# A change to a kernel

A Trainium2 kernel in raw Bass. Each change is traced through the code before it is run; then its result is given, and at the end why.

## The inputs

From the reference program:

~~~python
D_MODEL = 1024
BATCH = 1
SEQ = 256
DEPTH = 1
M_HEADS = 4
M_HEAD_DIM = D_MODEL // (2 * M_HEADS)
M_CHUNK = 64
CONV_W = 4
A_HEADS = 8
A_KV_GROUPS = 2
A_HPG = A_HEADS // A_KV_GROUPS
A_HEAD_DIM = D_MODEL // (2 * A_HEADS)
CMP_BLOCK = 32
CMP_STRIDE = 16
SEL_BLOCK = 64
SEL_TOP_N = 16
WINDOW = 512
Q_BLOCK = 128
FORCED_BONUS = 1e3
NUM_BUCKETS = 32
MAX_DISTANCE = 128
N_EXPERTS = 32
TOP_K = 4
D_EXPERT = D_MODEL
SWIGLU_LIMIT = 7.0
SWIGLU_ALPHA = 1.702
EXPERT_ROWS = 128
EPS = 1e-6
D_MIX = M_HEADS * M_HEAD_DIM + A_HEADS * A_HEAD_DIM
SPLIT_SIZES = (
    M_HEADS * M_HEAD_DIM,
    M_HEADS * M_HEAD_DIM,
    M_HEADS * M_HEAD_DIM,
    M_HEADS * M_HEAD_DIM,
    M_HEADS,
    M_HEADS,
    A_HEADS * A_HEAD_DIM,
    A_KV_GROUPS * A_HEAD_DIM,
    A_KV_GROUPS * A_HEAD_DIM,
    A_KV_GROUPS * A_HEAD_DIM,
    A_KV_GROUPS * A_HEAD_DIM,
    A_KV_GROUPS * A_HEAD_DIM,
    A_KV_GROUPS * A_HEAD_DIM,
    A_HEADS * 3,
)
D_IN = sum(SPLIT_SIZES)
DEPTH_2 = 2
def setup_inputs(seed=0):
    out = dict(first_inputs(seed))
    for name, value in second_inputs(seed + 1).items():
        if name != "x":
            out[name + "_2"] = value
    return out
def setup_inputs(seed=0):
    import zlib
    import numpy as np
    out = dict(_drawn_inputs(seed))
    spreads = {}
    factors = {'g_post_ffn': 3.16,
     'pos_cmp_k': 8.0,
     'b_router': 3.717,
     'b_up': 8.0,
     'b_down': 8.0,
     'q_norm_g_2': 8.0,
     'k_norm_g_2': 7.055,
     'lambda_q1_2': 3.279,
     'subln_g_2': 4.251,
     'b_rg_2': 8.0,
     'b_ig_2': 8.0,
     'rec_norm_g_2': 3.858,
     'norm_ffn_g_2': 3.72}
    for name, (base, spread) in spreads.items():
        noise = np.random.default_rng([zlib.crc32(name.encode()), seed]).standard_normal(out[name].shape)
        drawn = base * np.exp(spread * noise) if base else spread * noise
        out[name] = __import__('jax').numpy.asarray(drawn.astype(out[name].dtype))
    for name, factor in factors.items():
        out[name] = (out[name] * factor).astype(out[name].dtype)
    return out
~~~

## The kernel

This version passes the check below. Parts that the changes do not touch are left out, as marked.

~~~python
import math
from contextlib import ExitStack
import numpy as np
import concourse.bass as bass
from concourse import mybir
F32 = mybir.dt.float32
I32 = mybir.dt.int32
ALU = mybir.AluOpType
ACT = mybir.ActivationFunctionType
AX_X = mybir.AxisListType.X
P = 128
D = 1024
CHUNKS = D // P
S = 256
# ... lines 15 to 26 left out
E = 32
TOPK = 4
CAP = 64
GROUPS = 128 // CAP
WIDE = 1024 // GROUPS
# ... lines 32 to 51 left out
CONST_COLS = dict(ident=128, flip=128, causal=128, before=128, pick=512, iota=GROUPS * CAP, column=OVER, rev=384, fwd=480,
# ... lines 53 to 66 left out
def constants():
# ... lines 68 to 73 left out
    put("ident", (i == j).astype(np.float32))
# ... lines 75 to 150 left out
placed listed list_turned table_ready biases_in gates_turned gates_t steps_v steps_a ada_used cmp_w_in rows_copied c_in c_turned params2_in params2_turned lam_in lam_exp lam_read lam_made lru_log""".split()
PASS_SEMS = """sel_ready hot_ready pg_ready bias_used u_free sig_ready act_ready gathered x_rows
scattered x_copied x_turned pg_turned pg_rows act_turned act_t y_rows acc_done steps clamped""".split()
# ... lines 154 to 174 left out
def build(nc, x, c, w_ada, b_ada, g_pre_mix, g_post_mix, g_pre_ffn, g_post_ffn, w_in, b_gates, conv_qk,
          w_cmp_k, w_cmp_v, pos_cmp_k, pos_cmp_v, rel_bias, w_out, w_router, b_router, w_up, b_up,
          w_down, b_down, meta_tokens_2, norm_mix_g_2, w_in_2, q_norm_g_2, k_norm_g_2, lambda_q1_2,
# ... lines 178 to 187 left out
    with ExitStack() as ctx:
# ... lines 189 to 194 left out
        pb = [ctx.enter_context(nc.psum_tensor(f"bank{i}", [P, 512], F32)) for i in range(8)]
# ... lines 196 to 206 left out
        C = {n: cst[:, a:a + w] for n, (a, w) in cat.items()}
# ... lines 208 to 238 left out
        xin = yT[:].rearrange("p k n -> p (k n)")[:, 0:TT * D].rearrange("p (t d) -> p t d", t=TT)
# ... lines 240 to 274 left out
        VS = b1("v_nsa", [P, 2, TT, P])
        VM = b1("v_mlstm", [P, TT, 512])
        metain = VM[0:META, :, :].rearrange("p t n -> p (t n)")
        SO = b1("sig_o", [P, 4, S])
        KC = b1("k_cmp", [P, 2, NCMP])
        VC = b1("v_cmp", [NCMP, 2, AD])
        idle_h = hT[:].rearrange("p k n -> p (k n)")
        idle_s = sq[:].rearrange("p k n -> p (k n)")
        DE = b1("decay", [P, 2, 384])
        DE4 = idle_s[:, 0:4 * 384].rearrange("p (h n) -> p h n", h=MH)
        PT = idle_h[:, 0:4 * 384].rearrange("p (b n) -> p b n", b=4)
        FL = idle_s[:, 1600:1600 + 2 * MH]
        ND = idle_s[:, 1632:1632 + 2 * MH]
        head_bank = lambda h: pb[(0, 5, 6, 7)[h]]
        YR = lambda h: yT[:, 4 + h, 0:S]
        PR01 = idle_s[:, 0:4 * 384].rearrange("p (b n) -> p b n", b=4)
        prob_rows = lambda pair, side: DE[:, side, :] if pair % 3 == 2 else PR01[:, 2 * (pair % 3) + side, :]
        CL = idle_s[:, 1792:1792 + 16 * NCMP].rearrange("p (a i) -> p a i", a=16)
        YG = idle_h[:, 0:TT * D].rearrange("p (t d) -> p t d", t=TT)
        X1 = idle_s[:, 0:TT * D].rearrange("p (t d) -> p t d", t=TT)
        CM = idle_s[:, 1536:1600].rearrange("p (a i) -> p a i", a=4)
        TR = idle_h[0:AH, 0:384]
        PTC = ZC[:].rearrange("p k n -> p (k n)")[0:NCMP, 0:8 * S].rearrange("p (h n) -> p h n", h=AH)
        NM = b1("neg_max", [P, 16, 2])
        SM = b1("prob_sum", [P, 16, 2])
        GN = b1("gain_sb", [CHUNKS, P])
        one.close()
        two = ExitStack()
        b2 = lambda name, shape, dt=F32: sb(name, shape, dt, two)
# ... lines 304 to 310 stand in the diff
        RW = b2("router_work", [P, 8, TT, E])
        RS = b2("router_stats", [P, 8, TT])
# ... lines 313 to 319 stand in the diff
        psel = b2("psel", [P, TT, CAP])
        spent = lambda name, n: cst[:, cat[name][0]:cat[name][0] + n]
        pg = spent("flip", TT * P).rearrange("p (t n) -> p t n", t=TT)
        hot = b2("hot", [2 * E, CAP])
        xrow = spent("pick", WIDE)
        three_tiles = spent("rev", WIDE + S)
        xe = three_tiles[:, 0:WIDE].rearrange("p (k n) -> p k n", k=CHUNKS)
        pgt = three_tiles[:, WIDE:WIDE + S]
        work = b2("pass_work", [P, 4, WIDE])
        gl, sg, ye = (work[:, i, :] for i in range(3))
        act_e = gl
        actT = work[:, 3, :].rearrange("p (c n) -> p c n", n=P)
        last_double = b2("anteroom_last", [P, DOUBLE])
        YC = last_double[:, SLOT:DOUBLE].rearrange("p (k n) -> p k n", k=CHUNKS)
        two.close()
        def slab_src(kind, j):
            if kind == "ada":
                return w_ada[0, :, 256 * j:256 * j + 256].rearrange("(k p) n -> p k n", p=P)
            if kind == "w_in":
                return w_in[0, :, W_IN_COLS[j]:W_IN_COLS[j] + 256].rearrange("(k p) n -> p k n", p=P)
            return w_out[0, :, 256 * j:256 * j + 256].rearrange("(k p) n -> p k n", p=P)
        PAIRS = 2 * AH // 2
        score_bank = lambda pair, side: pb[(0, 6)[pair % 2] + side]
        heads_of = lambda pair: (2 * (pair // 2), 2 * (pair // 2) + 1)
        MOD_AT = 400
        y_bank = lambda j, t: pb[j] if t == 0 or j < 3 else pb[0]
        y_at = lambda j, t: slice(S * t, S * t + S) if j < 3 else slice(0, S)
        def mod_bank(p):
            return 6 + p % 2 if p < 4 else 7
# ... lines 349 to 354 left out
        def sync_block1(sp):
            sp.dma_start(CR[:], c[0].rearrange("(r p) -> r p", p=P)).then_inc(s["c_in"], 16)
            at_ident = cat["ident"][0]
# ... lines 358 to 393 left out
        def gpsimd_block1(pool):
# ... lines 395 to 397 left out
            pool.memset(mean_d[:], 1.0 / D).then_inc(s["const_ready"], 1)
# ... lines 399 to 410 left out
            pool.dma_start(gain_rows, bass.AP(gain_dram, 0, [[0, P], [1, D]])).then_inc(s["gain_moved"], 16)
        def expert_columns(act):
            turned = pb[0][:, 0:WIDE].rearrange("p (c g n) -> p c g n", c=WIDE // P, g=GROUPS)
            for k in range(CHUNKS):
                ins = act.activation(xe[:, k, :], turned[:, k % (WIDE // P), k // (WIDE // P), :], ACT.Identity, bias=PAB[:, 0, k:k + 1], scale=PAB[:, 1, k:k + 1])
            return ins
        def scalar_block1(act):
            st = Steps(act, s["steps_a"])
            def root(summed, bank, done):
                act.wait_ge(s[summed], 1)
                act.activation(rstd[:, 0:S], bank[:, 0:S], ACT.Sqrt, bias=eps[:]).then_inc(s[done], 1)
# ... lines 422 to 425 left out
            for t in range(TT):
                for half in range(2):
                    act.activation(xT[:, 4 * half:4 * half + 4, P * t:P * t + P],
                                   pb[2 * t + half][:].rearrange("p (k n) -> p k n", k=4), ACT.Copy)
            act.activation(xT[:, :, S:T2], pb[5][:, 0:CHUNKS * META].rearrange("p (k n) -> p k n", k=CHUNKS), ACT.Copy)\
# ... lines 431 to 433 left out
            act.activation(TR, pb[5][0:AH, 0:384], ACT.Copy).then_inc(s["trel_copied"], 1)
# ... lines 435 to 442 left out
            for b in range(4):
                ins = act.activation(BQ[:, 2 * b:2 * b + 2, :], pb[b][:].rearrange("p (h n) -> p h n", h=2), ACT.Copy)
# ... lines 445 to 463 left out
            for j in range(4):
# ... lines 465 to 467 left out
                act.activation(ZC[:, 2 * j:2 * j + 2, 3:3 + S], pair(2 + j), ACT.Copy).then_inc(s["z_out"], 1)
            z_wait(6)
            act.activation(KCV[:], pair(6), ACT.Copy).then_inc(s["z_out"], 1)
            conv_sigmoid(0)
            z_wait(7)
            act.activation(QT[:, 0:2, :], pair(7), ACT.Copy, scale=AD ** -0.5).then_inc(s["z_out"], 1)
            z_wait(8)
            act.activation(QT[:, 2:4, :], pair(8), ACT.Copy, scale=AD ** -0.5).then_inc(s["z_out"], 1)
            conv_sigmoid(1)
            for br in range(2):
                z_wait(9 + br)
                bank = pb[(9 + br) % 4]
                for g in range(AG):
                    for half in range(2):
                        act.activation(KD[AD * half:AD * half + AD, 2 * br + g, :], bank[AD * g:AD * g + AD, 0:S], ACT.Copy)
                act.activation(VS[:, br, :, :], bank[:, S:2 * S].rearrange("p (t n) -> p t n", t=2), ACT.Copy)\
# ... lines 484 to 486 left out
            for half in range(2):
                act.activation(KC[AD * half:AD * half + AD, :, :], pb[5][0:AD, 0:AG * NCMP].rearrange("e (g j) -> e g j", g=AG), ACT.Copy)
            for g in range(AG):
                ins = act.activation(VC[:, g, :], pb[6][32 * g:32 * g + NCMP, 0:AD], ACT.Copy)
# ... lines 491 to 494 left out
            def value_rows(j):
                z_wait(11 + j)
                act.activation(VM[:, :, 256 * j:256 * j + 256], pair(11 + j), ACT.Copy).then_inc(s["z_out"], 1)
# ... lines 498 to 509 left out
            for g in range(4):
                ins = act.activation(PTC[:, 2 * g:2 * g + 2, :], pb[7][32 * g:32 * g + NCMP, :].rearrange("p (h n) -> p h n", h=2), ACT.Copy)
            ins.then_inc(s["cmp_pt"], 1)
            for j in range(2):
                z_wait(13 + j)
                act.activation(SO[:, 2 * j:2 * j + 2, :], pair(13 + j), ACT.Sigmoid).then_inc(s["z_out"], 1)
            def pair_exp(p):
                act.wait_ge(s["max_ready"], p + 1)
                for side in range(2):
                    u, rows = 2 * p + side, prob_rows(p, side)
                    act.activation(rows[:, 0:P], rows[:, 0:P], ACT.Exp, bias=NM[:, u, 0:1], scale=-1.0, accum_out=SM[:, u, 0:1])
                    ins = act.activation(rows[:, P:384], rows[:, P:384], ACT.Exp, bias=NM[:, u, 1:2], scale=-1.0, accum_out=SM[:, u, 1:2])
                ins.then_inc(s["prob_ready"], 1)
            def pair_copy(p):
                act.wait_ge(s["p_turned"], p + 1)
                if p >= 2:
                    act.wait_ge(s["pv_made"], p - 1)
                for side in range(2):
                    ins = act.activation(PT[:, 2 * (p % 2) + side, :], pb[2 + side][:, 0:384], ACT.Copy)
                ins.then_inc(s["pt_ready"], 1)
                if p % 2 == 1 and p > 1:
                    heads_out(p // 2 - 1)
            def heads_out(c):
                act.wait_ge(s["pv_made"], 2 * c + 2)
                act.activation(yv[:, 4 + c, :], pb[4 + c % 2][:, 0:S], ACT.Copy).then_inc(s["ya_ready"], 1)
            for p in range(PAIRS + 1):
                if p < PAIRS:
                    pair_exp(p)
                if p >= 1:
                    pair_copy(p - 1)
            heads_out(3)
            act.wait_ge(s["ym_ready"], 4)
            act.wait_ge(s["pv_made"], PAIRS)
# ... lines 543 to 549 stand in the diff
                act.activation(YC[:, 2 * j:2 * j + 2, :], pb[5 + j % 2][:].rearrange("p (k n) -> p k n", k=2), ACT.Copy).then_inc(s["yg_cols"], 1)
            for j in range(4):
                if j < 3:
                    act.wait_ge(s["y_made"], j + 1)
                    for tile in range(TT):
                        ins = act.activation(X1[:, tile, 256 * j:256 * j + 256], y_bank(j, tile)[:, y_at(j, tile)], ACT.Square, accum_out=ST1[:, j, tile:tile + 1])
                    ins.then_inc(s["y_squared"], 1)
                else:
                    act.wait_ge(s["y_made"], 4)
                    for n, tile in enumerate((1, 0)):
                        if n:
                            act.wait_ge(s["yg_made"], 4)
                        act.activation(X1[:, tile, 256 * j:256 * j + 256], y_bank(j, tile)[:, y_at(j, tile)], ACT.Square, accum_out=ST1[:, j, tile:tile + 1]).then_inc(s["y_squared"], 1)
                if j >= 1:
                    columns_of_gained(j - 1)
            act.wait_ge(s["y_var"], 1)
            act.activation(ST1[:, 5, :], ST1[:, 4, :], ACT.Sqrt, bias=eps[:], scale=1.0 / D).then_inc(s["y_root"], 1)
            columns_of_gained(3)
            for b in range(4):
                act.wait_ge(s["x1_rows"], b + 1)
                tile, half = b // 2, slice(512 * (b % 2), 512 * (b % 2) + 512)
                act.activation(YG[:, tile, half], X1[:, tile, half], ACT.Square, accum_out=ST1[:, 7 + b % 2, tile:tile + 1]).then_inc(s["x1_squared"], 1)
            act.wait_ge(s["n2_var"], 1)
            act.activation(ST1[:, 10, :], ST1[:, 9, :], ACT.Sqrt, bias=eps[:], scale=1.0 / D).then_inc(s["y_root"], 1)
            act.wait_ge(s["n2_summed"], 1)
            for b in range(4):
                tile, half = b // 2, slice(512 * (b % 2), 512 * (b % 2) + 512)
                act.activation(h2[:, tile, half], X1[:, tile, half], ACT.Copy, scale=ST1[:, 11, tile:tile + 1]).then_inc(s["h2_rows"], 1)
            for b in range(4):
                act.wait_ge(s["x1_turned"], b + 1)
                act.activation(xv[:, 2 * b:2 * b + 2, :], pb[(1, 2, 5, 6)[b]][:].rearrange("p (k n) -> p k n", k=2), ACT.Copy).then_inc(s["x1_cols"], 1)
            act.wait_ge(s["logit_exp_in"], 1)
            act.activation(RW[:, 4, :, :], RW[:, 3, :, :], ACT.Exp).then_inc(s["logit_exp"], 1)
            act.wait_ge(q1["gathered"], 1)
            act.activation(xrow, pb[3][:, 0:WIDE], ACT.Copy).then_inc(q1["x_copied"], 1)
            act.wait_ge(q1["x_turned"], 1)
            expert_columns(act).then_inc(q1["x_rows"], 1)
            act.wait_ge(s["lam_in"], 1)
            act.activation(lam_sum[:, 1:2], lam_sum[:, 0:1], ACT.Exp).then_inc(s["lam_exp"], 1)
# ... lines 589 to 595 stand in the diff
            pc = lambda name, n: PC[:, r1[name]:r1[name] + n]
            def modulation_rows(p):
                if p < 4:
                    dve.wait_ge(s["ada_used"], 2 * p + 2)
                    dve.tensor_copy(MR[:, p % 2, :], pb[mod_bank(p)][:]).then_inc(s["rows_copied"], 1)
                    return
                if p >= 6:
                    dve.wait_ge(s["ada_cols"], p - 5)
                n = [EARLY_AT["ada", 2 * p + half] for half in range(2)]
                w = [slab(m % EARLY_SLOTS, CHUNKS, 256) for m in n]
                for m in n:
                    dve.wait_ge(slot_in[m % EARLY_SLOTS], 16 * (m // EARLY_SLOTS + 1))
                for k in range(CHUNKS):
                    for half in range(2):
                        acc = MR[:, p % 2, 256 * half:256 * half + 256]
                        if k:
                            ins = stt(acc, w[half][:, k, :], sc[:, k:k + 1], acc, ALU.mult, ALU.add)
                        else:
                            ins = ts(acc, w[half][:, k, :], sc[:, k:k + 1], None, ALU.mult)
                        if k == CHUNKS - 1:
                            ins.then_inc(s["ada_used"], 1)
                    if k < CHUNKS - 1:
                        st(ins)
            dve.wait_ge(s["c_sig"], 1)
            tt(sc[:], sc[:], pb[4][:, 448:448 + CHUNKS], ALU.mult).then_inc(s["c_silu"], 1)
            dve.wait_ge(s["residual_ready"], 1)
            tt(sqv, xv, xv, ALU.mult).then_inc(s["sq_ready"], 1)
            dve.wait_ge(s["var_ready"], 1)
            dve.reciprocal(rstd[:, 0:S], rstd[:, 0:S]).then_inc(s["rstd_ready"], 1)
# ... lines 625 to 680 left out
            for kv in range(2):
                for half in range(2):
                    for g in range(AG):
                        rows_g = slice(AD * g, AD * g + AD)
# ... lines 685 to 797 left out
            for j in range(4):
                a = slice(256 * j, 256 * j + 256)
# ... lines 800 to 815 left out
            for b in range(4):
                tile, half = b // 2, slice(512 * (b % 2), 512 * (b % 2) + 512)
# ... lines 818 to 875 left out
            st(tt(gx[:, :, 0:E], RW[:, 4, :, :], spread_last(RS[:, 2, :], E), ALU.mult))
            dve.tensor_copy(gx[:, :, E:E * BLOCKS].rearrange("p t (b e) -> p t b e", e=E),
                            gx[:, :, 0:E].unsqueeze(2).broadcast_to([P, TT, BLOCKS - 1, E]))
            dve.memset(gx[:, :, E1 - 1:E1], 0.0).then_inc(s["gates_ready"], 1)
# ... lines 880 to 899 left out
        def tensor_block1(pe):
            mm, tp = pe.matmul, pe.transpose
            ident = C["ident"]
# ... lines 903 to 905 left out
            def modulation(p):
# ... lines 907 to 909 left out
                for j in (2 * p, 2 * p + 1):
                    w = arrive(EARLY_AT["ada", j])
                    for k in range(CHUNKS):
                        g = 32 * (k % 4)
                        ins = mm(bank[g:g + 32, 256 * (j % 2):256 * (j % 2) + 256], sc[:, k:k + 1].broadcast_to([P, 32]), w[:, k, :],
                                 start=(k < 4), stop=(k >= 4), skip_group_check=True)
# ... lines 916 to 928 left out
            tp(pb[4][:, 448:448 + CHUNKS], CR[:], ident[0:CHUNKS, 0:CHUNKS]).then_inc(s["c_turned"], 1)
            pe.wait_ge(s["x_in"], 32)
            for t in range(TT):
                for k in range(CHUNKS):
                    tp(pb[2 * t + k // 4][:, P * (k % 4):P * (k % 4) + P], xin[:, t, P * k:P * k + P], ident)
            for k in range(CHUNKS):
                ins = tp(pb[5][:, META * k:META * k + META], metain[:, P * k:P * k + P], ident[0:META, 0:META])
# ... lines 936 to 944 left out
            tp(pb[4][:, 0:n1], PR1[:], ident[0:n1, 0:n1])
            tp(pb[4][:, n1:n1 + 64], POSR[:], ident[0:64, 0:64]).then_inc(s["params_turned"], 1)
# ... lines 947 to 1003 left out
            def turn_gate_rows():
                pe.wait_ge(s["rows_ready"], 1)
                pe.wait_ge(s["bias_ready"], 1)
                for t in range(TT):
                    tp(pb[6][:, MH * t:MH * t + MH], GW[:, 5, P * t:P * t + P], ident[0:MH, 0:MH])
                    ins = tp(pb[6][:, 2 * MH + MH * t:2 * MH + MH * t + MH], MM[:, 1, P * t:P * t + P], ident[0:MH, 0:MH])
                ins.then_inc(s["a_turned"], 1)
                pe.wait_ge(s["params2_in"], 16 * N_PARAM2)
                tp(pb[5][:, 0:n2], PR2[:], ident[0:n2, 0:n2]).then_inc(s["params2_turned"], 1)
# ... lines 1013 to 1018 left out
            half = lambda h: slice(AD * (h % 2), AD * (h % 2) + AD)
# ... lines 1020 to 1027 left out
            def turn_cmp():
                pe.wait_ge(s["cmp_prob"], 1)
                for side in range(2):
                    for t in range(TT):
                        for c in range(4):
                            g, a = 32 * c, S * side + P * t
                            ins = mm(pb[7][g:g + NCMP, a:a + P], CL[:, 8 * side + 4 * t + c, :], ident, start=True, stop=True,
                                     skip_group_check=True)
# ... lines 1036 to 1059 left out
            def turn_head(h):
                pe.wait_ge(s["row_scaled"], h + 1)
                bank = pb[(3, 5)[h // 2]]
                for t in range(TT):
                    a = S * (h % 2) + P * t
                    ins = tp(bank[:, a:a + P], YR(h)[:, P * t:P * t + P], ident)
# ... lines 1066 to 1084 left out
            for part in range(2):
                for m in range(PAIRS_L):
# ... lines 1087 to 1089 left out
                    for g in range(AG):
                        ins = mm(pb[6][32 * g:32 * g + NCMP, 0:AD], block[:, 1, g, :], WCV[:, i, :], start=(i == 0), stop=(i == CMP_STRIDE - 1),
                                 skip_group_check=True)
# ... lines 1093 to 1115 left out
            def scores(p):
# ... lines 1117 to 1123 left out
                for q, keys in ((slice(0, P), slice(0, P)), (slice(P, S), slice(0, S))):
# ... lines 1125 to 1128 left out
            def turn(p):
# ... lines 1130 to 1135 left out
                for side in range(2):
                    for b in range(3):
                        ins = tp(pb[2 + side][:, P * b:P * b + P], prob_rows(p, side)[:, P * b:P * b + P], ident)
                ins.then_inc(s["p_turned"], 1)
            def values(p):
# ... lines 1141 to 1146 left out
                v = slice(AD * (c // 2), AD * (c // 2) + AD)
# ... lines 1148 to 1164 left out
            tp(pb[2][0:CHUNKS, 128:256], gt1[:], ident)
            by_pair = pb[2][:, 304:320].rearrange("p (v j a) -> p v j a", v=2, a=2)
            for k in range(2):
                for a in range(2):
                    mm(by_pair[AD * k:AD * k + AD, :, :, a], ident[:, a:P:2], AB[:, :, k:CHUNKS:2], start=True, stop=True)
# ... lines 1170 to 1184 left out
            def turn_gained(j):
# ... lines 1186 to 1188 left out
                for m in range(2):
                    for t in range(TT):
                        ins = tp(pb[5 + j % 2][:, S * m + P * t:S * m + P * t + P], YG[:, t, 256 * j + P * m:256 * j + P * m + P], ident)
                ins.then_inc(s["yg_turned"], 1)
            def route(j):
                pe.wait_ge(s["yg_cols"], j + 1)
                for t in range(TT):
                    for k in (2 * j, 2 * j + 1):
                        ins = mm(pb[7][:, E * t:E * t + E], YC[:, k, P * t:P * t + P], wr[:, k, :], start=(k == 0 and t == 0), stop=(k == CHUNKS - 1),
                                 skip_group_check=True)
# ... lines 1199 to 1217 left out
            for b in range(4):
# ... lines 1219 to 1221 left out
                for m in range(2):
                    k = 2 * b + m
                    for t in range(TT):
                        ins = tp(pb[(1, 2, 5, 6)[b]][:, S * m + P * t:S * m + P * t + P], X1[:, t, P * k:P * k + P], ident)
# ... lines 1226 to 1239 left out
        bankU0, bankU1, bankY, bankG = pb[0], pb[1], pb[2], pb[3]
# ... lines 1241 to 1266 left out
        def gpsimd_experts(pool):
            pool.sem_inc(ante_copied, EXPERT_SLABS)
            pool.wait_ge(s["table_ready"], 1)
            def copy_in(j, arrived, before):
                pool.wait_ge(ante_in[j % ANTE], arrived)
                for half in range(2):
                    k = 2 * j + half
                    pool.wait_ge(expert_used, EXPERT_SLABS * before + (k + 1))
                    pool.sem_inc(ante_free, 1)
                    pool.tensor_copy(ring[:, k, :], anteroom(j % ANTE)[:, SLOT * half:SLOT * half + SLOT]).then_inc(ante_copied, 1)
            one = pool.value_load(table[0:1, 2, 0:1], min_val=1, max_val=ITEMS)
            for j in range(EXPERT_DOUBLES):
                copy_in(j, 16 * (j // ANTE + 1), one)
            with pool.Fori(0, E - 2) as n:
                before = pool.value_load(table[0:1, 2, bass.ds(n + 1, 1)], min_val=1, max_val=ITEMS)
                for j in range(EXPERT_DOUBLES):
                    copy_in(j, n * 32 + 32 + 16 * (j // ANTE + 1), before)
        def tensor_pass(pe, q):
            mm, tp, ident = pe.matmul, pe.transpose, C["ident"]
            def arrived(j, i, e):
                return (slot_in[j - j % 2], 16 * (filled_before(j - j % 2) + 1)) if type(i) is int else (ante_copied, EXPERT_SLABS * e + (j + 1))
            def gather(i):
                pe.wait_ge(q["sel_ready"], i + 1)
                for t in range(TT):
                    for g in range(GROUPS):
                        ins = mm(bankG[CAP * g:CAP * g + CAP, 0:WIDE], psel[:, t, :], h2[:, t, WIDE * g:WIDE * g + WIDE],
                                 start=(t == 0), stop=(t == 1))
                ins.then_inc(q["gathered"], 1)
            def turn_rows(i):
                pe.wait_ge(q["x_copied"], i + 1)
                for c in range(WIDE // P):
                    ins = tp(bankU0[:, P * c:P * c + P], xrow[:, 256 * (c // 2) + c % 2:256 * (c // 2) + 256:2], ident)
                ins.then_inc(q["x_turned"], 1)
            def scatter(i, done):
                pe.wait_ge(q["y_rows"], i + 1)
                pe.wait_ge(q["pg_rows"], i + 1)
                for k in range(WIDE // P):
                    for g in range(GROUPS):
                        r = slice(CAP * g, CAP * g + CAP)
                        ins = mm(pb[4 + (WIDE // P * g + k) // 2][:, S * (k % 2):S * (k % 2) + S], ye[r, P * k:P * k + P], pgt[r, :],
                                 start=False, stop=False, skip_group_check=True)
                ins.then_inc(done, 1)
            def up(i, e, halfway=None):
                pe.wait_ge(q["hot_ready"], i + 1)
                pe.wait_ge(q["u_free"], i + 1)
                pe.wait_ge(q["x_rows"], i + 1)
                pe.sem_inc(item_begun, 1)
                for b, bank in ((1, bankU1), (0, bankU0)):
                    for g in range(GROUPS):
                        r = slice(E * b, E * b + E)
                        ins = mm(bank[CAP * g:CAP * g + CAP, 0:WIDE], hot[r, :], bup[r, WIDE * g:WIDE * g + WIDE], start=True, stop=False)
                ins.then_inc(q["bias_used"], 1)
                for k in range(CHUNKS):
                    if halfway and k == CHUNKS // 2:
                        halfway()
                    pe.wait_ge(*arrived(k, i, e))
                    for b, bank in enumerate((bankU0, bankU1)):
                        for g in range(GROUPS):
                            a = D * b + WIDE * g
                            ins = mm(bank[CAP * g:CAP * g + CAP, 0:WIDE], xe[:, k, :], ring[:, k, a:a + WIDE], start=False, stop=(k == CHUNKS - 1))
                    ins.then_inc(expert_used, 1)
            def down(i, e):
                pe.wait_ge(q["act_ready"], i + 1)
                for c in range(WIDE // P):
                    ins = tp(bankY[:, P * c:P * c + P], act_e[:, 256 * (c // 2) + c % 2:256 * (c // 2) + 256:2], ident)
                ins.then_inc(q["act_turned"], 1)
                pe.wait_ge(q["u_free"], i + 2)
                turn_rows(i + 1)
                pe.wait_ge(q["pg_ready"], i + 1)
# ... lines 1336 to 1343 stand in the diff
                    rows_ = actT[:, k % (WIDE // P), CAP * (k // (WIDE // P)):CAP * (k // (WIDE // P)) + CAP]
                    for g in range(GROUPS):
                        ins = mm(bankY[CAP * g:CAP * g + CAP, 0:WIDE], rows_, w[:, WIDE * g:WIDE * g + WIDE], start=(k == 0), stop=(k == CHUNKS - 1))
                    if k % 2:
                        ins.then_inc(expert_used, 1)
            gather(0)
# ... lines 1350 to 1360 stand in the diff
            up(0, 0, turn_gates)
            gather(1)
# ... lines 1363 to 1371 stand in the diff
            with pe.Fori(1, count) as i:
                e = pass_expert(pe, i)
                up(i, e)
                pe.wait_ge(q["pg_rows"], i + 1)
                gather(i + 1)
                scatter(i, q["scattered"])
                down(i, e)
            scatter(count, q["acc_done"])
        def tensor_experts(pe):
            pe.wait_ge(s["h2_rows"], 4)
            tensor_pass(pe, q1)
        def scalar_pass(act, q, count):
            def rows_in(i):
                act.wait_ge(q["gathered"], i + 1)
                act.activation(xrow, bankG[:, 0:WIDE], ACT.Copy).then_inc(q["x_copied"], 1)
            def columns_in(i):
                act.wait_ge(q["x_turned"], i + 1)
                expert_columns(act).then_inc(q["x_rows"], 1)
            with act.Fori(0, count) as i:
                act.wait_ge(q["u_free"], i + 2)
                act.activation(sg, gl, ACT.Sigmoid, scale=ALPHA).then_inc(q["sig_ready"], 1)
                rows_in(i + 1)
                columns_in(i + 1)
                act.wait_ge(q["pg_turned"], i + 2)
                act.wait_ge(q["scattered"], i + 1)
                act.activation(pgt, bankG[:, 0:S], ACT.Copy).then_inc(q["pg_rows"], 1)
                act.wait_ge(expert_used, EXPERT_SLABS * i + 2 * EXPERT_SLABS)
                act.activation(ye, bankY[:, 0:WIDE], ACT.Copy).then_inc(q["y_rows"], 1)
            act.wait_ge(q["acc_done"], 1)
        def scalar_experts(act):
            act.wait_ge(s["table_ready"], 1)
            scalar_pass(act, q1, passes(act))
        def vector_pass(dve, q, count):
            ts = dve.tensor_scalar
            place = lambda i: pass_place(dve, i)
            expert = lambda i: pass_expert(dve, i)
            def select(j):
                for t in range(TT):
                    ins = ts(psel[:, t, :], C["iota"][:, 0:CAP], pmx[:, t, bass.ds(j, 1)], None, ALU.is_equal)
                ins.then_inc(q["sel_ready"], 1)
            def one_hot(e):
                dve.tensor_copy(hot[:], cst[0:2 * E, bass.ds(cat["twice"][0] + e, 1)].broadcast_to([2 * E, CAP])).then_inc(q["hot_ready"], 1)
            with dve.Fori(0, count) as i:
                dve.wait_ge(q["gathered"], i + 1)
                select(place(i + 1))
                dve.wait_ge(q["bias_used"], i + 1)
                one_hot(expert(i + 1))
                dve.wait_ge(q["pg_turned"], i + 1)
                j = place(i)
                for t in range(TT):
                    ins = ts(pg[:, t, :], C["iota"], pmx[:, t, bass.ds(j, 1)], gx[:, t, bass.ds(j, 1)], ALU.is_equal, ALU.mult)
                ins.then_inc(q["pg_ready"], 1)
                dve.wait_ge(expert_used, EXPERT_SLABS * i + EXPERT_SLABS + 8)
                lin = bankU1[:, 0:WIDE]
                ts(gl, bankU0[:, 0:WIDE], LIMIT, None, ALU.min).then_inc(q["u_free"], 1)
                ts(lin, lin, LIMIT, -LIMIT, ALU.min, ALU.max).then_inc(q["clamped"], 1)
                dve.wait_ge(q["u_free"], i + 2)
                dve.wait_ge(q["clamped"], i + 1)
                dve.scalar_tensor_tensor(lin, lin, 1.0, gl, ALU.add, ALU.mult).then_inc(q["steps"], 1)
                dve.wait_ge(q["steps"], i + 1)
# ... lines 1432 to 1438 stand in the diff
            dve.wait_ge(s["gates_ready"], 1)
            vector_pass(dve, q1, passes(dve))
        three = ExitStack()
        b3 = lambda name, shape, dt=F32: sb(name, shape, dt, three)
        QK = b3("qk2", [P, 8, T2])
        V2 = b3("v2", [P, 2, 512])
        VT = b3("v2_tail", [48, 512])
        PB = b3("probs2", [P, 2, 2, 416])
        PM = b3("probs_meta", [P, 2, 48])
        PL = b3("probs_tail", [P, 3, META])
        ATT = b3("tail_t", [META, P])
        WG = b3("w_gates2", [P, 2, 4, HD2])
        NM2 = b3("neg_max2", [P, 2, 4])
        SM2 = b3("prob_sum2", [P, 2, 4])
        NMT = b3("neg_max_tail", [P, 2])
        SMT = b3("prob_sum_tail", [P, 2])
        SS = b3("row_stats", [P, 5, 8])
        SOUT = b3("out_stats", [P, 3, H2])
        FA = b3("ffn_act", [P, NF, T2])
        three.close()
        QT2, KT2 = QK[:, 0:4, :], QK[:, 4:8, :]
        FS = PB[:].rearrange("p a c n -> p (a c n)")[:, 0:4 * T2].rearrange("p (k n) -> p k n", k=4)
        flat_fa = FA[:].rearrange("p k n -> p (k n)")
        XR = flat_fa[:, 0:4 * (T2 + 3)].rearrange("p (k n) -> p k n", k=4)
        FSv = flat_fa[:, 0:4 * T2].rearrange("p (k n) -> p k n", k=4)
        part = lambda i: flat_fa[:, 1100 + 4 * T2 * i:1100 + 4 * T2 * (i + 1)].rearrange("p (k n) -> p k n", k=4)
        XC, GT, RG, IG = (part(i) for i in range(4))
        INNER = sq[:, 0:4, :]
        WORK = QK[:, 0:4, :]
# ... lines 1468 to 1488 left out
        outb = QK[:].rearrange("p k n -> p (k n)")[:, 0:TT * D].rearrange("p (t d) -> p t d", t=TT)
# ... lines 1490 to 1524 left out
        def sync_block2(sp):
# ... lines 1526 to 1537 left out
            for half in range(2):
                sp.wait_ge(*at("rows_out", 2 * half + 2))
                a = slice(512 * half, 512 * half + 512)
                sp.dma_start(rows_of[:, :, a], outb[:, :, a]).then_inc(t2["stored"], 16)
            sp.wait_ge(*at("stored", 32))
        def tensor_block2(pe):
            mm, tp, ident = pe.matmul, pe.transpose, C["ident"]
# ... lines 1545 to 1548 left out
            def over_partitions(bank, n, sem, count, done):
                pe.wait_ge(*at(sem, count))
                mm(pb[bank][:, 0:n], ones[:], sq[:, 0, 0:n], start=True, stop=True).then_inc(t2[done], 1)
# ... lines 1552 to 1556 left out
            for l in range(L2):
# ... lines 1558 to 1584 left out
                def lru_gates(c):
# ... lines 1586 to 1589 left out
                    for half in range(2):
                        for r in range(2):
                            q = slice(HD2 * half, HD2 * half + HD2)
# ... lines 1593 to 1616 left out
                for k in range(CHUNKS):
                    for g, w in enumerate((*w_q, *w_k)):
                        ins = mm(pb[0][32 * g:32 * g + 32, 0:256], hT[:, k, S - META:T2], w[:, k, :], start=(k == 0), stop=(k == CHUNKS - 1),
                                 skip_group_check=True)
                ins.then_inc(t2["rows_made"], 1)
                def turn_rows(j, bank):
                    pe.wait_ge(*at("roped", 5 * l + j + 1))
                    for c in range(4 if j < 4 else 2):
                        rows = QN[:, j, P * c:P * c + P] if j < 4 else TN[:, P * c:P * c + P]
                        ins = tp(pb[bank][:, P * c:P * c + P], rows, ident)
# ... lines 1627 to 1640 left out
                def scores(h):
                    if h >= 1:
                        pe.wait_ge(*at("max2", 4 * l + h))
                    for a, b, queries, keys in ((0, P, slice(0, P), slice(0, P)), (P, P + META, slice(0, P), slice(S, T2)),
                                                (P + META, 416, slice(P, S), slice(0, T2))):
                        for c in range(2):
                            r = slice(HD2 * c, HD2 * c + HD2)
                            ins = mm(pb[4 + c][:, a:b], QT2[r, h, queries], KT2[r, h, keys], start=True, stop=True)
                    ins.then_inc(t2["scored2"], 1)
                def turn(h):
# ... lines 1651 to 1653 left out
                    for b, a in enumerate((0, P + META, 2 * P + META)):
                        tp(pb[1][:, P * b:P * b + P], PB[:, h % 2, 0, a:a + P], ident)
                    tp(pb[1][0:48, 384:512], PM[:, h % 2, :], ident).then_inc(t2["turned2"], 1)
                def values(h):
                    pe.wait_ge(*at("at2", 4 * l + h + 1))
                    e, p, q = slice(P * h, P * h + P), AT[:, h % 2, :], ATM[:, h % 2, :]
# ... lines 1660 to 1673 left out
                if l == 0:
                    for c, bank in enumerate((3, 6)):
                        r = slice(HD2 * c, HD2 * c + HD2)
                        for h in range(H2):
                            ins = mm(pb[bank][32 * h:32 * h + 32, 0:META], QT2[r, h, S - META:T2], KT2[r, h, S:T2], start=True, stop=True,
                                     skip_group_check=True)
# ... lines 1680 to 1688 left out
                for k in range(CHUNKS):
                    for g in range(2):
                        ins = mm(pb[6][32 * g:32 * g + META, 0:256], hT[:, k, S:T2], w_v[g][:, k, :], start=(k == 0), stop=(k == CHUNKS - 1),
                                 skip_group_check=True)
# ... lines 1693 to 1695 left out
                if l == 0:
                    pe.wait_ge(*at("tail_mixed", 1))
                    tp(pb[3][0:META, 256:384], PL[:, 2, :], ident).then_inc(t2["tail_turned"], 1)
# ... lines 1699 to 1724 left out
                for t in range(2):
                    pe.wait_ge(*at("o2_rows", o_rows(l, t)))
                    for h in range(H2):
                        ins = tp(pb[(7, 2)[t]][:, P * h:P * h + P], OR[:, t, P * h:P * h + P], ident)
                    ins.then_inc(t2["o2_turned"], 1)
                if l == 0:
                    pe.wait_ge(*at("o2_rows", 3))
                    for h in range(H2):
                        ins = tp(pb[3][:, META * h:META * h + META], OR[0:META, 2, P * h:P * h + P], ident[0:META, 0:META])
# ... lines 1734 to 1761 left out
                def final_rows(half):
                    pe.wait_ge(*at("down_added", 8 * l + 4 * half + 4))
                    for t in range(TT):
                        for i in range(4):
                            ins = tp(pb[4 + 2 * half + t][:, P * i:P * i + P], xT[:, 4 * half + i, P * t:P * t + P], ident)
# ... lines 1767 to 1797 left out
        def scalar_block2(act):
# ... lines 1799 to 1805 left out
            root(rstd[:, 0:S], pb[0][:, 0:S], 1.0 / D).then_inc(t2["m_root"], 1)
            for k in range(CHUNKS):
                act.wait_ge(*at("m_x", k + 1))
                act.activation(yT[:, k, :], xT[:, k, :], ACT.Copy, scale=PC[:, r2["norm_mix_g_2"] + k:r2["norm_mix_g_2"] + k + 1]).then_inc(t2["n_u"], 1)
                act.activation(sq[:, k, :], xT[:, k, :], ACT.Square).then_inc(t2["n_sq"], 1)
            for l in range(L2):
                n = NEEDED[l]
                act.wait_ge(*at("n_summed", l + 1))
                root(rstd[:], pb[4][:, 0:T2], 1.0 / D).then_inc(t2["n_root"], 1)
# ... lines 1815 to 1832 left out
                def rows_in(j, bank):
                    act.wait_ge(*at("rows_turned", 5 * l + j + 1))
                    if j < 4:
                        dst = (KT2, QT2)[j // 2][:, :, P * (j % 2):P * (j % 2) + P]
                        ins = act.activation(dst, pb[bank][:].rearrange("p (c n) -> p c n", c=4), ACT.Copy)
                    else:
                        tail = pb[bank][:, 0:256].rearrange("p (c g r) -> p g c r", c=2, g=4)[:, :, :, META:32]
                        for i, dst in enumerate((QT2, KT2)):
                            ins = act.activation(dst[:, :, S:T2].rearrange("p (g c) r -> p g c r", c=2), tail[:, 2 * i:2 * i + 2, :, :], ACT.Copy)
# ... lines 1842 to 1870 left out
                def values_in(t):
                    act.wait_ge(*at("v_made", 3 * l + t + 1))
                    if t < 2:
                        act.activation(V2[:, t, :], pb[(7, 2)[t]][:], ACT.Copy).then_inc(t2["v_out"], 1)
                        return
                    for dst in (0, 32):
                        for g in range(2):
                            ins = act.activation(VT[dst:dst + META, 256 * g:256 * g + 256], pb[6][32 * g:32 * g + META, 0:256], ACT.Copy)
# ... lines 1879 to 1887 left out
                def turned_in(h):
# ... lines 1889 to 1891 left out
                    act.activation(AT[:, h % 2, :], pb[1][:, 0:384], ACT.Copy)
                    act.activation(ATM[:, h % 2, :], pb[1][0:48, 384:512], ACT.Copy).then_inc(t2["at2"], 1)
# ... lines 1894 to 1911 left out
                if l == 0:
                    act.wait_ge(*at("tail_turned", 1))
                    act.activation(ATT[:], pb[3][0:META, 256:384], ACT.Copy).then_inc(t2["tail_t"], 1)
# ... lines 1915 to 1932 left out
                for k in range(CHUNKS):
                    act.wait_ge(*at("out2_added", 8 * l + k + 1))
                    act.activation(hT[:, k, 0:n], xT[:, k, 0:n], ACT.Copy, scale=PC[:, r2["norm_ffn_g_2"] + 8 * l + k:r2["norm_ffn_g_2"] + 8 * l + k + 1])\
                       .then_inc(t2["f_u"], 1)
                act.wait_ge(*at("f_summed", l + 1))
                root(rstd[:, 0:n], pb[3][:, 0:n], 1.0 / D).then_inc(t2["f_root"], 1)
# ... lines 1939 to 1949 left out
                if l + 1 < L2:
                    for k in range(CHUNKS):
                        act.wait_ge(*at("down_added", 8 * l + k + 1))
                        gain = r2["norm_mix_g_2"] + 8 * (l + 1) + k
                        act.activation(yT[:, k, :], xT[:, k, :], ACT.Copy, scale=PC[:, gain:gain + 1]).then_inc(t2["n_u"], 1)
            for b in range(4):
                act.wait_ge(*at("x_out", b + 1))
                half, t = b // 2, b % 2
                act.activation(outb[:, t, 512 * half:512 * half + 512], pb[4 + b][:], ACT.Copy).then_inc(t2["rows_out"], 1)
        def vector_block2(dve):
# ... lines 1960 to 1981 left out
            for l in range(L2):
# ... lines 1983 to 1987 left out
                low, high = slice(0, ROPE // 2), slice(ROPE // 2, ROPE)
# ... lines 1989 to 2207 left out
_INS = ['x', 'c', 'w_ada', 'b_ada', 'g_pre_mix', 'g_post_mix', 'g_pre_ffn', 'g_post_ffn', 'w_in', 'b_gates', 'conv_qk',
        'w_cmp_k', 'w_cmp_v', 'pos_cmp_k', 'pos_cmp_v', 'rel_bias', 'w_out', 'w_router', 'b_router', 'w_up', 'b_up',
        'w_down', 'b_down', 'meta_tokens_2', 'norm_mix_g_2', 'w_in_2', 'q_norm_g_2', 'k_norm_g_2', 'lambda_q1_2',
        'lambda_k1_2', 'lambda_q2_2', 'lambda_k2_2', 'subln_g_2', 'conv_w_2', 'conv_b_2', 'w_rg_2', 'b_rg_2',
        'w_ig_2', 'b_ig_2', 'lru_L_2', 'rec_norm_g_2', 'w_out_2', 'norm_ffn_g_2', 'w_gu_2', 'w_down_2']
_OUTS = [((1, S, D), 'float32')]
# ... lines 2214 to 2231 left out
~~~

## The check

Each version is built for the chip and then run in the instruction-level simulator with its race detector on. The run must end, and the outputs must be finite and agree with the reference within bounds. A version can fail by a data race, a semaphore race, a deadlock, NaN or inf, wrong values, a read of memory that it has not written, or a refusal by the build. The simulator fills memory that was never written with NaN and refuses most reads of bytes that still belong to an earlier tile. The race detector takes semaphore waits and drains, with what follows from them, as order. Queue order serves between TensorE's matmuls and transposes, except in the row-tile case below; on another engine it does not order a compute instruction's write after an earlier compute instruction's read, whatever the distance. It also counts as data races, when nothing orders them, two engines on one PSUM bank and 32-partition quadrant, reads included; two matmuls from different row tiles of one tiling mode into one bank and quadrant; and two Pool instructions in which different Q7 cores both read or both write the same 16 partitions, the cores being counted from each operand's start partition. A wait on an engine's compute instruction covers its earlier compute instructions. Most reads of SBUF or PSUM bytes last written under another tensor's name are refused, padding included.

## Change 1, to the kernel above

~~~diff
--- before.py
+++ after.py
@@ -304,7 +304,7 @@
         E1 = 32 * BLOCKS + 1
         h2 = b2("h2_rows_sb", [P, TT, D])
         bup = b2("b_up_sb", [2 * E, D])
-        bdn = b2("b_down_sb", [E, D])
+        bdn = b2("b_down_sb", [P, D // 4])
         LG = b2("logits", [P, TT, E])
         SIDE = b2("router_sides", [P, 3, E])
         ST1 = b2("tail_stats", [P, 16, TT])
@@ -313,7 +313,7 @@
         V8 = b2("top8", [P, TT, 8])
         pmx = b2("place", [P, TT, E1])
         gx = b2("gate_of", [P, TT, E1])
-        gtT = b2("gates_t_sb", [E, S])
+        gtT = b2("gates_t_sb", [P, S])
         over = b2("over", [P, 5, OVER])
         pickc = b2("pick_col", [P, 1])
         table = b2("list_table", [1, 3, ITEMS + 1], I32)
@@ -543,7 +543,8 @@
             act.dma_start(h2[:], x[0].rearrange("(t p) d -> p t d", p=P)).then_inc(s["xr_in"], 16)
             for b in range(2):
                 act.dma_start(bup[E * b:E * b + E, :], b_up[0, :, D * b:D * b + D]).then_inc(s["biases_in"], 16)
-            act.dma_start(bdn[:], b_down[0]).then_inc(s["biases_in"], 16)
+            for g in range(4):
+                act.dma_start(bdn[E * g:E * g + E, :], b_down[0, :, 256 * g:256 * g + 256]).then_inc(s["biases_in"], 16)
             act.activation(ST1[:, 15, 0:1], eps[:], ACT.Sqrt)
             def columns_of_gained(j):
                 act.wait_ge(s["yg_turned"], j + 1)
@@ -589,7 +590,7 @@
             st(act.activation(lru_c[:, 1, :], lru_c[:, 0, :], ACT.Exp))
             act.activation(lru_c[:, 2, :], lru_c[:, 1, :], ACT.Ln, bias=ones[:, 0:1]).then_inc(s["lru_log"], 1)
             act.wait_ge(s["gates_turned"], 1)
-            act.activation(gtT[:], pb[5][0:E, 0:S], ACT.Copy).then_inc(s["gates_t"], 1)
+            act.activation(gtT[:], pb[5][:, 0:S], ACT.Copy).then_inc(s["gates_t"], 1)
         def vector_block1(dve):
             st = Steps(dve, s["steps_v"])
             tt, ts, stt = dve.tensor_tensor, dve.tensor_scalar, dve.scalar_tensor_tensor
@@ -1336,8 +1337,10 @@
                 for t in range(TT):
                     ins = tp(bankG[:, P * t:P * t + P], pg[:, t, :], ident)
                 ins.then_inc(q["pg_turned"], 1)
-                pe.wait_ge(q["act_t"], i + 1)
+                pe.wait_ge(q["act_t"], 2 * i + 1)
                 for k in range(CHUNKS):
+                    if k == 2:
+                        pe.wait_ge(q["act_t"], 2 * i + 2)
                     if k % 2 == 0:
                         pe.wait_ge(*arrived(8 + k // 2, i, e))
                     w = slab(8 + k // 2, 2, D)[:, k % 2, :]
@@ -1350,11 +1353,11 @@
             turn_rows(0)
             pe.wait_ge(s["listed"], 1)
             tp(pb[6][0:1, 256:256 + ITEMS + 1], pickc[0:ITEMS + 1, :], ident[0:ITEMS + 1, 0:ITEMS + 1]).then_inc(s["list_turned"], 1)
-            pe.wait_ge(s["biases_in"], 48)
+            pe.wait_ge(s["biases_in"], 96)
             def turn_gates():
                 pe.wait_ge(s["gates_ready"], 1)
                 for t in range(TT):
-                    ins = tp(pb[5][0:E, P * t:P * t + P], gx[:, t, 0:E], ident)
+                    ins = tp(pb[5][:, P * t:P * t + P], gx[:, t, 0:4 * E], ident)
                 ins.then_inc(s["gates_turned"], 1)
                 pe.wait_ge(s["lam_exp"], 1)
                 mm(pb[4][:, 0:2], lam_sum[:, 1:2].broadcast_to([4, P]), C["pair"][0:4, :], start=True, stop=True).then_inc(s["lam_made"], 1)
@@ -1363,9 +1366,11 @@
             pe.wait_ge(s["lam_read"], 1)
             pe.wait_ge(s["table_ready"], 1)
             pe.wait_ge(s["gates_t"], 1)
-            for k in range(CHUNKS):
-                ins = mm(pb[4 + k // 2][:, S * (k % 2):S * (k % 2) + S], bdn[:, P * k:P * k + P], gtT[:],
-                         start=(k % 2 == 0), stop=False, skip_group_check=True)
+            for m in range(2):
+                for g in range(4):
+                    r = slice(E * g, E * g + E)
+                    ins = mm(pb[4 + g][:, S * m:S * m + S], bdn[r, P * m:P * m + P], gtT[r, :], start=(m == 0), stop=False,
+                             skip_group_check=True)
             ins.then_inc(q["scattered"], 1)
             down(0, 0)
             count = passes(pe)
@@ -1432,7 +1437,8 @@
                 dve.wait_ge(q["sig_ready"], i + 1)
                 dve.tensor_tensor(act_e, lin, sg, ALU.mult).then_inc(q["act_ready"], 1)
                 dve.wait_ge(q["act_turned"], i + 1)
-                dve.tensor_copy(actT, bankY[:, 0:WIDE].rearrange("p (c n) -> p c n", n=P)).then_inc(q["act_t"], 1)
+                for a in range(0, WIDE // P, 2):
+                    dve.tensor_copy(actT[:, a:a + 2, :], bankY[:, P * a:P * a + S].rearrange("p (c n) -> p c n", n=P)).then_inc(q["act_t"], 1)
             dve.wait_ge(q["acc_done"], 1)
         def vector_experts(dve):
             dve.wait_ge(s["table_ready"], 1)
~~~

### Trace

1. The diff, in order.
- `bdn` goes from [E, D] to [P, D // 4]: 4096 to 1024 bytes per partition.
- `gtT` goes from [E, S] to [P, S]: 1024 bytes either way.
- The ACT load of `b_down` goes from one DMA to four, each [32, 256], all on `biases_in`.
- The ACT copy into `gtT` reads `pb[5][:, 0:S]` instead of 32 partitions.
- The PE wait in `down` becomes `act_t` >= 2i+1 before k=0 and >= 2i+2 at k=2.
- The wait on `biases_in` goes from 48 to 96.
- `turn_gates` transposes `gx[:, t, 0:4 * E]` into all partitions of `pb[5]`.
- The bias matmuls become m over 2 and g over 4, with K=32, into banks 4 to 7.
- The DVE copy into `actT` is split in two, each half with an `act_t` increment.

2. Bias load. For g=0..3, partitions 32g..32g+31 receive `b_down[0, :, 256g:256g+256]`, so all 128 partitions and 256 columns are written under the name `bdn`. Increments on `biases_in` are 2 x 16 for `bup` plus 4 x 16, which is 96. The PE wait asks for 96, the full total, so no partial DMA count can satisfy it early.

3. Does the smaller `bdn` disturb other storage? Later tensors of stack two move down by 3072 bytes per partition, so no space is lost. Which stack-one bytes they now cover depends on left-out allocation lines. The printed ACT uses of this region stand behind `ym_ready` >= 4 and `pv_made` >= PAIRS. The remaining overlaps cannot be decided from the printed lines.

4. Gates. `gx[:, :, 0:E]` is written first, and `st` separates it from the copy into `E:E*BLOCKS`, which repeats the gates. The memset of the last column carries `gates_ready`, and a wait on it covers the earlier DVE copy. With S=256 and CAP=64, four blocks per expert cover every token, giving E1=129 and 0:128 all gates. The BLOCKS definition itself is left out. Row 32g+e of the transpose then holds the gate of expert e for each g. The shape is [128, 128] in and [128, 128] out per t, columns 0..255 of bank 5.

5. Are quadrants 1 to 3 of bank 5 free at that point? The last printed ACT reader is the `x1_cols` copy from bank 5 at b=2. It precedes the ACT `logit_exp` instruction, which DVE needs before forming `gates_ready`, and PE waits on `gates_ready`. That reader is ordered. `gates_turned` then orders the ACT copy after both transposes, and `gates_t` orders the bias matmuls after the copy.

6. Bias matmuls. For g=2, m=1 the stationary operand is `bdn[64:96, 128:256]`, that is b_down columns 512+128 = 640..767, chunk k=5. The old code put chunk 5 in bank 4+5//2=6 at columns 256..511, and the new target is `pb[6][:, 256:512]`. These match. Both operands start at partition 64.

7. Do different row tiles meet in one bank? Row tile g writes only bank 4+g, for m=0 and again for m=1. Tiles 0..3 go to banks 4, 5, 6, 7, so no two share a bank. The later `scatter` matmuls use K=64 and stand behind `pg_rows`, whose ACT producer waits on `scattered`, incremented by the last bias matmul. A wait on that covers the earlier ones. `pb[4][:, 0:2]` from the lambda matmul is behind `lam_read`.

8. Accumulate flags. For each bank, m=0 has start=True and clears the bits of the whole 2 KiB bank on all four quadrants. m=1 has start=False on disjoint columns 256..511, finds clear bits and overwrites. The Trainium skill's PSUM page gives this as a valid idiom, so the sums match the old ones.

9. `actT` counts. WIDE // P = 4, so the DVE loop has a=0 and a=2. Copy a=0 reads `bankY[:, 0:256]` into `actT[:, 0:2, :]`, and copy a=2 reads `bankY[:, 256:512]` into `actT[:, 2:4, :]`. In pass 0 the semaphore goes 1, 2; in pass 3 it goes 7, 8; in the last pass i it ends at 2i+2. PE waits match: 1 and 2 in pass 0, 7 and 8 in pass 3. For `actT`, k=0,1 use chunks 0,1 and k=2,3 use chunks 2,3, which the second wait covers. The read-after-write of `actT` is ordered.

10. Does the first wait still protect `bankY`? The act transposes sit in `bankY = pb[2]`, columns 0..511. The down matmul at k=0 is `mm(bankY[CAP * g:CAP * g + CAP, 0:WIDE], rows_, w[...], start=(k == 0), ...)`, which writes all 512 columns of that same bank. Before, `act_t` >= i+1 meant the single DVE copy had read the whole bank.

Now pass 0: PE waits `act_t` >= 1, met when copy a=0 completes. The only other wait before the k=0 matmul is `arrived(8, 0, 0)`, a weight DMA that says nothing about copy a=2. PE may therefore overwrite columns 256..511 while the second DVE copy reads them, or before it does.

11. Does another wait in between imply copy a=2? The preceding PE waits are `act_ready`, `u_free`, `x_copied`, `pg_ready` and `act_t` itself. `act_ready` and `u_free` come from DVE instructions before the copies. `pg_ready` >= i+1 comes earlier in the same DVE trip. `x_copied` is an ACT copy of bank 3. In a middle trip, `arrived` waits on `ante_copied`, which is fed by Pool from `expert_used` of earlier matmuls, again not by copy a=2. The wait for 2i+2 stands at k=2, after four matmuls (k=0,1 by g=0,1) have already written `bankY`.

12. This is a write after read with no edge on identical bytes, and also PE and DVE on one bank in every quadrant. The Trainium skill's PSUM page says a TensorE write against a VectorE read of one bank and quadrant is a collision even on disjoint columns. It recurs in every pass, first in `down(0, 0)`.

13. Weighing. The bias and gate rework closes in counts, layout and row tiles; the shifted stack stays undecided. The split `act_t` leaves the second copy's read of `pb[2]` unordered with the k=0 matmul on every schedule. Wrong values could follow, but the detector is expected to report the race first.

Verdict before the run: it fails with a data race (chance of passing: 3 in 100).

### Result

The version failed with a data race.

~~~text
PsumBankConflict: PSUM bank conflict (core 0): PE WRITE(bank2) and the earlier DVE READ(bank2) both use PSUM bank 2, partitions 0-31, and nothing orders them: the earlier instruction is DVE instruction #450 and engine PE is only synchronized with DVE instructions through #449.
Prior Instruction I-2218 : DVE TensorCopy out=[dt.float32@pass_work_set+1792:[[2048, 128], [1, 256]]] in=[dt.float32@bank2_set+256:[[512, 128], [1, 256]]]  update:S[main_act_t]++1
Current Instruction I-4230 :  PE Matmult wait:S[slot_in8]>=16 out=[dt.float32@bank2_set:[[512, 64], [1, 512]]] in=[dt.float32@ring_and_columns_set+16384:[[33152, 128], [1, 512]], dt.float32@pass_work_set+1536:[[2048, 128], [1, 64]]] start_tensor_calc=True stop_tensor_calc=False tile_size=(128, 64) tile_position=(0, 0) 
  F
~~~

## Trying a fix

Steps 10 to 12 found this fault. DVE #450, reading bank2_set+256, is copy a=2; #449 is copy a=0, all that `act_t` >= 1 covers. PE I-4230 is the k=0 matmul of `down(0, 0)`. The early start needs another bank: `bankU1`, whose readers end at `act_ready`.

~~~diff
--- before.py
+++ after.py
@@ -1330,5 +1330,5 @@
                 pe.wait_ge(q["act_ready"], i + 1)
                 for c in range(WIDE // P):
-                    ins = tp(bankY[:, P * c:P * c + P], act_e[:, 256 * (c // 2) + c % 2:256 * (c // 2) + 256:2], ident)
+                    ins = tp(bankU1[:, P * c:P * c + P], act_e[:, 256 * (c // 2) + c % 2:256 * (c // 2) + 256:2], ident)
                 ins.then_inc(q["act_turned"], 1)
                 pe.wait_ge(q["u_free"], i + 2)
@@ -1439,5 +1439,5 @@
                 dve.wait_ge(q["act_turned"], i + 1)
                 for a in range(0, WIDE // P, 2):
-                    dve.tensor_copy(actT[:, a:a + 2, :], bankY[:, P * a:P * a + S].rearrange("p (c n) -> p c n", n=P)).then_inc(q["act_t"], 1)
+                    dve.tensor_copy(actT[:, a:a + 2, :], bankU1[:, P * a:P * a + S].rearrange("p (c n) -> p c n", n=P)).then_inc(q["act_t"], 1)
             dve.wait_ge(q["acc_done"], 1)
         def vector_experts(dve):
~~~

The early matmuls write bank 2 while copy a=2 reads bank 1. The transposes into bank 1 follow the last use of `lin` through `act_ready`, and the next `up` follows both copies through the k=2 wait. Bank 2's ACT reader remains ordered by `y_rows` in `scatter`. Counts and space are unchanged. The remaining risk is a hidden fault in the moved storage of stack two or in later passes, which the stopped run did not reach. Chance of passing: 89 in 100.

The patched version passed the check.

The run confirms that the race is gone and that no other fault shows in the check; it was not run on a chip. The patch cures the fault and keeps the split copy and both waits, so the early matmuls at k=0 and 1 stay. It gives up only the idle time of `bankU1` between `act_ready` and the next `up`. That `y_rows` orders the ACT read of `bankY` rests partly on starting counts in left-out lines.

## Why change 1 failed

The deciding rule is in the check and in the Trainium skill's PSUM page: a TensorE write against a VectorE read of one bank and quadrant collides, disjoint columns included. Before the change, one copy and one wait for `i + 1` covered the whole read. By that page a chip can be harmed too where the two overlap in time (error 1004 and wrong reads), and activations overwritten before the second copy are lost.

The trace in hindsight. The forecast of a data race was right. Steps 10 to 12 decided it, naming the copy, bank and matmul, `down(0, 0)` included. Step 3 left the shifted stack open, and step 4 rested on a BLOCKS whose definition is left out. The patched version keeps the four-way `bdn` and `gtT` layout, the row tiles, the bias flags and the shifted addresses and passes, so the check found no fault in them together; it tested none of them alone. The trace named no second fault, and none showed.

To carry over. When one evacuation of a PSUM bank is split into pieces with separate increments, check the consumer's waits twice: for the data it reads, and for the last piece's read before any matmul writes a quadrant of that bank which the piece reads. If the early start is wanted, one way is to let the consumer write another bank, or to put the data being read in another bank, as the patch did; the earlier readers of the bank chosen must be done.
